# A change to a kernel

A Trainium2 kernel in Tile for eight cores. Each change is traced through the code before it is run; then its result is given, and at the end why.

## The reference

~~~python
import math
import jax, jax.numpy as jnp
from jax import lax
import numpy as np
D_MODEL = 1024
BATCH = 1
SEQ = 1024
DEPTH = 1
CHUNK = 64
Q_BLOCK = 128
SB_HEADS = 8
SB_HEAD_DIM = 64
SB_WIDTH = SB_HEADS * SB_HEAD_DIM
CA_HEADS = 8
CA_HEAD_DIM = 64
CA_WIDTH = CA_HEADS * CA_HEAD_DIM
CA_LEFT_CHUNKS = 8
CA_BAND = (CA_LEFT_CHUNKS + 1) * CHUNK
CA_PAD = CA_LEFT_CHUNKS * CHUNK
REL_CLIP = 128
N_REL = 2 * REL_CLIP + 1
IN_COLS = 3 * SB_WIDTH + 3 * CA_WIDTH + 2 * D_MODEL
PEER_HEADS = 8
PEER_N_KEYS = 128
PEER_N_EXPERTS = PEER_N_KEYS * PEER_N_KEYS
PEER_QUERY_DIM = 256
PEER_HALF = PEER_QUERY_DIM // 2
PEER_TOPK = 16
PEER_TOKEN_BLOCK = 128
RMS_EPS = 1e-6
NEG_INF = -1e30
kernel_name = "hybrid_stickbreak_chunkattn_peer"
def rmsnorm(x, g):
    xf = x.astype(jnp.float32)
    y = xf * lax.rsqrt(jnp.mean(xf * xf, axis=-1, keepdims=True) + RMS_EPS)
    return (y * g.astype(jnp.float32)).astype(x.dtype)
def split_in_proj(p):
    widths = (SB_WIDTH,) * 3 + (CA_WIDTH,) * 3 + (D_MODEL, D_MODEL)
    cuts = np.cumsum(widths)[:-1].tolist()
    return jnp.split(p, cuts, axis=-1)
def stick_breaking_attention(q, k, v):
    B, S, H, Dh = q.shape
    scale = 1.0 / math.sqrt(Dh)
    kf = k.astype(jnp.float32)
    vf = v.astype(jnp.float32)
    key_pos = jnp.arange(S)
    def one_block(i):
        start = i * Q_BLOCK
        qb = lax.dynamic_slice_in_dim(q, start, Q_BLOCK, axis=1).astype(jnp.float32)
        z = jnp.einsum('bqhd,bkhd->bhqk', qb, kf) * scale
        qpos = start + jnp.arange(Q_BLOCK)
        causal = (key_pos[None, :] < qpos[:, None])[None, None]
        log_1m = jnp.where(causal, jax.nn.log_sigmoid(-z), 0.0)
        after = lax.cumsum(log_1m, axis=3, reverse=True) - log_1m
        w = jnp.where(causal, jnp.exp(jax.nn.log_sigmoid(z) + after), 0.0)
        return jnp.einsum('bhqk,bkhd->bqhd', w, vf)
    out = lax.map(one_block, jnp.arange(S // Q_BLOCK))
    return jnp.moveaxis(out, 0, 1).reshape(B, S, H, Dh)
def chunked_rel_attention(q, k, v, rel_table):
    B, S, H, Dh = q.shape
    scale = 1.0 / math.sqrt(Dh)
    kp = jnp.pad(k, ((0, 0), (CA_PAD, 0), (0, 0), (0, 0)))
    vp = jnp.pad(v, ((0, 0), (CA_PAD, 0), (0, 0), (0, 0)))
    rel = jnp.arange(CHUNK)[:, None] + CA_PAD - jnp.arange(CA_BAND)[None, :]
    bias = rel_table.astype(jnp.float32)[:, jnp.clip(rel, -REL_CLIP, REL_CLIP) + REL_CLIP]
    def one_chunk(c):
        start = c * CHUNK
        qc = lax.dynamic_slice_in_dim(q, start, CHUNK, axis=1).astype(jnp.float32)
        kb = lax.dynamic_slice_in_dim(kp, start, CA_BAND, axis=1).astype(jnp.float32)
        vb = lax.dynamic_slice_in_dim(vp, start, CA_BAND, axis=1).astype(jnp.float32)
        s = jnp.einsum('bqhd,bkhd->bhqk', qc, kb) * scale + bias[None]
        valid = (start - CA_PAD + jnp.arange(CA_BAND)) >= 0
        s = jnp.where(valid[None, None, None, :], s, NEG_INF)
        p = jax.nn.softmax(s, axis=-1)
        return jnp.einsum('bhqk,bkhd->bqhd', p, vb)
    out = lax.map(one_chunk, jnp.arange(S // CHUNK))
    return jnp.moveaxis(out, 0, 1).reshape(B, S, H, Dh)
def peer_ffn(h, w_query, sub_keys, expert_u, expert_v):
    B, S, D = h.shape
    tokens = h.reshape(B * S // PEER_TOKEN_BLOCK, PEER_TOKEN_BLOCK, D)
    keys_f = sub_keys.astype(jnp.float32)
    def one_block(xb):
        xf = xb.astype(jnp.float32)
        q = (xb @ w_query).astype(jnp.float32).reshape(PEER_TOKEN_BLOCK, PEER_HEADS, 2, PEER_HALF)
        scores = jnp.einsum('thpc,hpnc->thpn', q, keys_f)
        top_v, top_i = lax.top_k(scores, PEER_TOPK)
        cand_v = (top_v[:, :, 0, :, None] + top_v[:, :, 1, None, :]).reshape(
            PEER_TOKEN_BLOCK, PEER_HEADS, PEER_TOPK * PEER_TOPK)
        cand_i = (top_i[:, :, 0, :, None] * PEER_N_KEYS + top_i[:, :, 1, None, :]).reshape(
            PEER_TOKEN_BLOCK, PEER_HEADS, PEER_TOPK * PEER_TOPK)
        best_v, best_pos = lax.top_k(cand_v, PEER_TOPK)
        expert_idx = jnp.take_along_axis(cand_i, best_pos, axis=-1)
        g = jax.nn.softmax(best_v, axis=-1)
        u = expert_u[expert_idx].astype(jnp.float32)
        a = jax.nn.gelu(jnp.einsum('thkd,td->thk', u, xf), approximate=False)
        vsel = expert_v[expert_idx].astype(jnp.float32)
        return jnp.einsum('thk,thkd->td', g * a, vsel).astype(xb.dtype)
    out = lax.map(one_block, tokens)
    return out.reshape(B, S, D)
def setup_float32(seed: int = 0) -> dict:
    key = jax.random.key(0)
    ks = jax.random.split(key, 16)
    f32 = jnp.float32
    nrm = lambda k, shape, s: jax.random.normal(k, shape, f32) * s
    return {
        "x": nrm(ks[0], (BATCH, SEQ, D_MODEL), 1.0),
        "norm_mix": 1.0 + nrm(ks[1], (DEPTH, D_MODEL), 0.02),
        "w_in": nrm(ks[2], (DEPTH, D_MODEL, IN_COLS), D_MODEL ** -0.5),
        "w_sb_proj": nrm(ks[3], (DEPTH, SB_WIDTH, D_MODEL), SB_WIDTH ** -0.5),
        "w_ca_proj": nrm(ks[4], (DEPTH, CA_WIDTH, D_MODEL), CA_WIDTH ** -0.5),
        "ca_rel_bias": nrm(ks[5], (DEPTH, CA_HEADS, N_REL), 0.5),
        "w_out": nrm(ks[6], (DEPTH, D_MODEL, D_MODEL), D_MODEL ** -0.5),
        "norm_ffn": 1.0 + nrm(ks[7], (DEPTH, D_MODEL), 0.02),
        "peer_w_query": nrm(ks[8], (DEPTH, D_MODEL, PEER_HEADS * PEER_QUERY_DIM), D_MODEL ** -0.5),
        "peer_sub_keys": nrm(ks[9], (DEPTH, PEER_HEADS, 2, PEER_N_KEYS, PEER_HALF), PEER_HALF ** -0.5),
        "peer_u": nrm(ks[10], (DEPTH, PEER_N_EXPERTS, D_MODEL), D_MODEL ** -0.5),
        "peer_v": nrm(ks[11], (DEPTH, PEER_N_EXPERTS, D_MODEL), 0.5),
        "norm_final": 1.0 + nrm(ks[12], (D_MODEL,), 0.02),
    }
def reference_float32(x, norm_mix, w_in, w_sb_proj, w_ca_proj, ca_rel_bias, w_out, norm_ffn,
              peer_w_query, peer_sub_keys, peer_u, peer_v, norm_final):
    B, S, _ = x.shape
    for layer in range(DEPTH):
        h = rmsnorm(x, norm_mix[layer])
        proj = h @ w_in[layer]
        q_sb, k_sb, v_sb, q_ca, k_ca, v_ca, gate_sb, gate_ca = split_in_proj(proj)
        sb4 = lambda t: t.reshape(B, S, SB_HEADS, SB_HEAD_DIM)
        ca4 = lambda t: t.reshape(B, S, CA_HEADS, CA_HEAD_DIM)
        o_sb = stick_breaking_attention(sb4(q_sb), sb4(k_sb), sb4(v_sb)).reshape(B, S, SB_WIDTH)
        o_ca = chunked_rel_attention(ca4(q_ca), ca4(k_ca), ca4(v_ca),
                                     ca_rel_bias[layer]).reshape(B, S, CA_WIDTH)
        br_sb = (o_sb.astype(x.dtype) @ w_sb_proj[layer]).astype(jnp.float32)
        br_ca = (o_ca.astype(x.dtype) @ w_ca_proj[layer]).astype(jnp.float32)
        merged = (jax.nn.sigmoid(gate_sb.astype(jnp.float32)) * br_sb
                  + jax.nn.sigmoid(gate_ca.astype(jnp.float32)) * br_ca)
        x = x + merged.astype(x.dtype) @ w_out[layer]
        h2 = rmsnorm(x, norm_ffn[layer])
        x = x + peer_ffn(h2, peer_w_query[layer], peer_sub_keys[layer],
                         peer_u[layer], peer_v[layer])
    return rmsnorm(x, norm_final)
_drawn_inputs = setup_float32
def setup_float32(seed=0):
    import zlib
    import numpy as np
    out = dict(_drawn_inputs(seed))
    spreads = {}
    factors = {}
    for name, (base, spread) in spreads.items():
        noise = np.random.default_rng([zlib.crc32(name.encode()), seed]).standard_normal(out[name].shape)
        drawn = base * np.exp(spread * noise) if base else spread * noise
        out[name] = __import__('jax').numpy.asarray(drawn.astype(out[name].dtype))
    for name, factor in factors.items():
        out[name] = (out[name] * factor).astype(out[name].dtype)
    return out
def setup_inputs():
    return {k: jnp.asarray(v).astype(jnp.bfloat16) for k, v in setup_float32(0).items()}
def reference(**inputs):
    out = reference_float32(**{k: v.astype(jnp.float32) for k, v in inputs.items()})
    return jax.tree.map(lambda v: v.astype(jnp.bfloat16), out)
~~~

## The kernel

This version passes the check below. Parts that the changes do not touch are left out, as marked.

~~~python
import concourse.bass as bass
from concourse import mybir
P = 128
BF = mybir.dt.bfloat16
F32 = mybir.dt.float32
I32 = mybir.dt.int32
ACT = mybir.ActivationFunctionType
OP = mybir.AluOpType
AX = mybir.AxisListType
GROUPS = [list(range(8))]
EPS = 1e-6
NEG = -1e30
RECTS = [(0, 1, 16), (1, 1, 8), (2, 2, 5), (4, 4, 3), (8, 8, 1)]
NCAND = sum(na * nb for _, na, nb in RECTS)
def input_shard_spec():
    ax = ("core_a", "core_b", "hbm")
    return {
        "peer_u": (None, ax, None),
        "peer_v": (None, ax, None),
        "ca_rel_bias": (None, ax, None),
    }
def kernel(tc, ins, outs):
    nc = tc.nc
    with tc.sbuf_pool(name="sb", bufs=1) as sb, tc.psum_pool(name="ps", bufs=1) as ps, tc.tile_pool(
        name="dr", bufs=1, space=bass.MemoryType.DRAM
    ) as dr:
        _body(tc, nc, sb, ps, dr, ins, outs)
class Arena:
    def __init__(self, pool):
        self.pool, self.top = pool, 0
    def take(self, nbytes):
        off = self.top
        self.top += (nbytes + 31) // 32 * 32
        return off
def _body(tc, nc, sb, ps, dr, ins, outs):
    V, S, T, G = nc.vector, nc.scalar, nc.tensor, nc.gpsimd
    arena = Arena(sb)
    def at(off, shape, dt, name):
        return sb.tile(shape, dt, name=name, offset=off)
    def new(shape, dt, name):
        n = 1
        for s in shape[1:]:
            n *= s
        return at(arena.take(n * mybir.dt.size(dt)), shape, dt, name)
    def bank(name, shape=None, dt=F32):
        return ps.tile(shape or [P, 512], dt, name=name, tag="bank", bufs=8)
    def sm(name, shape, dt):
        return bank(name, shape, dt)
    HF = [slice(0, 512), slice(512, 1024)]
    PE_, ACT_, DVE_ = mybir.EngineType.PE, mybir.EngineType.Activation, mybir.EngineType.DVE
    K = 1024
    A32 = arena.take(32 * K)
    B32 = arena.take(32 * K)
    C32 = arena.take(32 * K)
    D32 = arena.take(32 * K)
    E18 = arena.take(18 * K)
    F8 = arena.take(8 * K)
    H8 = arena.take(8 * K)
    R24 = arena.take(24 * K)
    epst = new([P, 2], F32, "epst")
    G.memset(epst[:], EPS)
    def sqrt_table():
        S.activation(out=epst[:, 1:2], in_=epst[:, 0:1], func=ACT.Sqrt)
    X4 = arena.take(4 * K)
    wz = at(X4 + 2 * K, [P, 512], BF, "wz")
    V.memset(wz[:], 0.0)
    def warm(n):
        pw = bank("warm")
        for _ in range(n):
            T.matmul(pw[:], lhsT=wz[:, 0:P], rhs=wz[:], start=True, stop=True)
    warm(6)
    sqrt_table()
    def const(name, base, pattern, cm, op, fill, init):
        t = new([P, P], BF, name)
        G.memset(t[:], init)
        G.affine_select(out=t[:], in_=t[:], pattern=pattern, compare_op=op, fill=fill, base=base, channel_multiplier=cm)
        return t
    ident = const("ident", 0, [[-1, P]], 1, OP.is_equal, 0.0, 1.0)
    flip = const("flip", -127, [[1, P]], 1, OP.is_equal, 0.0, 1.0)
    ntri = const("ntri", 0, [[-1, P]], 1, OP.is_ge, 0.0, -1.0)
    nones = new([P, P], BF, "nones")
    G.memset(nones[:], -1.0)
    iota_c = new([P, P, 4], BF, "iota_c")
    G.iota(iota_c[:], pattern=[[1, P], [0, 4]], base=0, channel_multiplier=0, allow_small_or_imprecise_dtypes=True)
    iota_n = new([P, P], I32, "iota_n")
    G.iota(iota_n[:], pattern=[[1, P]], base=0, channel_multiplier=0)
    iota_a = new([P, 16, 16], BF, "iota_a")
    G.iota(iota_a[:], pattern=[[1, 16], [0, 16]], base=0, channel_multiplier=0, allow_small_or_imprecise_dtypes=True)
    posc = new([P, NCAND], I32, "posc")
    off = 0
    for a0, na, nb in RECTS:
        G.iota(posc[:, off : off + na * nb], pattern=[[16, na], [1, nb]], base=a0 * 16, channel_multiplier=0)
        off += na * nb
    selz = new([P, 240], BF, "selz")
    G.memset(selz[:], 0.0)
    x = ins["x"]
    xs = at(A32, [P, 8, 1024], BF, "xs")
    xown = new([P, 1024], BF, "xown")
    w_in = ins["w_in"][0].rearrange("(k p) c -> p k c", p=P)
    wqkv = at(R24, [P, 8, 384], BF, "wqkv")
    wg = at(R24 + 6 * K, [P, 8, 256], BF, "wg")
    ed = dr.tile([1, 512], BF, name="ed")
    biasE = at(R24 + 16 * K, [P, 384], BF, "biasE")
# ... lines 104 to 112 left out
    for n in range(1, 4, 2):
        nc.sync.dma_start(out=xs[:, n, :], in_=x[0, n * P : (n + 1) * P, :])
    gain8 = new([16, P], BF, "gain8")
    nc.scalar.dma_start(out=gain8[0:8], in_=ins["norm_mix"][0].rearrange("(k p) -> k p", p=P))
    nc.scalar.dma_start(out=gain8[8:16], in_=ins["norm_ffn"][0].rearrange("(k p) -> k p", p=P))
# ... lines 118 to 122 left out
    for b in range(2):
        nc.sync.dma_start(
            out=wg[:, :, b * 128 : b * 128 + 128], in_=w_in[:, :, bass.ds(pid * 128 + 3072 + b * 1024, 128)]
        )
    src = bass.AP(tensor=ed.tensor, offset=ed.offset + 1, ap=[[1, P], [1, 384]])
# ... lines 128 to 130 left out
    for i in range(16):
        m = i if i < 12 else 17 - i
        off = F8 + m * 2 * K if m < 4 else B32 + 16 * K + (m - 4) * 2 * K
        un.append(at(off, [P, 1024], BF, "un"))
    def un_load(i):
        nc.sync.dma_start(out=un[i][:], in_=ins["peer_u"][0, i * P : (i + 1) * P, :])
    for i in range(8):
        un_load(i)
    wproj = at(C32, [P, 8, 1024], BF, "wproj")
    nc.sync.dma_start(out=wproj[0:64], in_=ins["w_sb_proj"][0].rearrange("(s d) n -> d s n", d=64))
    nc.sync.dma_start(out=wproj[64:128], in_=ins["w_ca_proj"][0].rearrange("(s d) n -> d s n", d=64))
    wout = at(C32 + 16 * K, [P, 8, 1024], BF, "wout")
    nc.sync.dma_start(out=wout[:], in_=ins["w_out"][0].rearrange("(k p) c -> p k c", p=P))
    for i in range(8, 12):
        un_load(i)
    keys = at(B32 + 8 * K, [P, 16, P], BF, "keys")
    nc.sync.dma_start(out=keys[:], in_=ins["peer_sub_keys"][0].rearrange("h p n c -> n (h p) c"))
    gmixf = new([P, 8], F32, "gmixf")
    gffnf = new([P, 8], F32, "gffnf")
    ssq = new([P, 12], F32, "ssq")
    rstd = new([P, 12], F32, "rstd")
    def sumsq(on_act, src_, col, rows=slice(0, P)):
        n = src_.shape[-1]
        junk = at(H8 + (4 if on_act else 6) * K, [P, 1024], BF, "junk")
        if on_act:
            S.activation(out=junk[rows, 0:n], in_=src_, func=ACT.Square, accum_out=ssq[rows, col : col + 1])
        else:
            V.tensor_tensor_reduce(
                out=junk[rows, 0:n], in0=src_, in1=src_, scale=1.0, scalar=0.0, op0=OP.mult, op1=OP.add,
                accum_out=ssq[rows, col : col + 1],
            )
    def rs(col, rows=slice(0, P)):
        r = rstd[rows, col : col + 1]
        S.activation(out=r, in_=ssq[rows, col : col + 1], func=ACT.Sqrt, scale=1.0 / 1024, bias=epst[rows, 0:1])
        V.reciprocal(r, r)
        return r
    hT = at(A32 + 16 * K, [P, 8, 1024], BF, "hT")
    qz = at(R24 + 10 * K, [P, 1024], BF, "qz")
    qc = at(X4, [P, 1024], BF, "qc")
    V.memset(qz[64:128], 0.0)
    V.memset(qc[0:64], 0.0)
    kT = at(R24 + 12 * K, [P, 1024], BF, "kT")
    vv = at(R24 + 14 * K, [P, 8, P], BF, "vv")
    def cp(on_act, out, in_):
        if on_act:
            S.activation(out=out, in_=in_, func=ACT.Copy)
        else:
            V.tensor_copy(out, in_)
    def fold(lo, hi, on_act=(2, 5, 7)):
        for k in range(8):
            if k in on_act:
                S.activation(out=wqkv[:, k, lo:hi], in_=wqkv[:, k, lo:hi], func=ACT.Copy, scale=gmixf[:, k : k + 1])
            else:
                V.tensor_scalar(wqkv[:, k, lo:hi], wqkv[:, k, lo:hi], gmixf[:, k : k + 1], None, OP.mult)
    def foldg():
        for k in range(8):
            if k in (2, 5, 7):
                S.activation(out=wg[:, k, :], in_=wg[:, k, :], func=ACT.Copy, scale=gmixf[:, k : k + 1])
            else:
                V.tensor_scalar(wg[:, k, :], wg[:, k, :], gmixf[:, k : k + 1], None, OP.mult)
    def qk(hf, blk, mid=None):
        pq = bank("pq")
        for k in range(8):
            if k == 4 and mid:
                mid()
            T.matmul(pq[:], lhsT=wqkv[:, k, blk * P : (blk + 1) * P], rhs=hT[:, k, HF[hf]], start=k == 0, stop=k == 7)
        return pq
    rbs = at(E18 + 9 * K, [P, 1024], F32, "rbs")
    rhl = new([P, 8], BF, "rhl")
    def scales(hf):
        c = slice(hf * 4, hf * 4 + 4)
        S.activation(out=rstd[:, c], in_=ssq[:, c], func=ACT.Sqrt, scale=1.0 / 1024, bias=epst[:, 0:1])
        V.reciprocal(rstd[:, c], rstd[:, c])
        V.tensor_copy(rhl[:, c], rstd[:, c])
        dg = at(E18 + (13 + hf) * K, [P, 4, P], BF, "dg")
        G.tensor_tensor(
            dg[:], ident[:].unsqueeze(1).to_broadcast([P, 4, P]), rhl[:, c].unsqueeze(2).to_broadcast([P, 4, P]), OP.mult
        )
        return dg
    def spread(hf, dg):
        rb = bank("rb", [P, 4, P])
        T.matmul(rb[:], lhsT=nones[:], rhs=dg[:], start=True, stop=True)
        S.activation(out=rbs[:, HF[hf]], in_=rb[:].rearrange("p n t -> p (n t)"), func=ACT.Copy)
    def qk_out(hf, blk, pq):
        for dst, r in ((kT, slice(0, P)),) if blk else ((qz, slice(0, 64)), (qc, slice(64, P))):
            V.scalar_tensor_tensor(dst[r, HF[hf]], pq[r], (-0.125, -1.0)[blk], rbs[r, HF[hf]], OP.mult, OP.mult)
    def vmm(hf, pv=None, ns=range(4)):
        pv = pv or bank("pv", [P, 4, P])
        for n in ns:
            for k in range(8):
                T.matmul(
                    pv[:, n, :], lhsT=hT[:, k, (hf * 4 + n) * P : (hf * 4 + n + 1) * P], rhs=wqkv[:, k, 256:384], start=k == 0, stop=k == 7
                )
        return pv
    def v_out(hf, pv):
        for n in range(4):
            m = hf * 4 + n
            if True:
                S.activation(out=vv[:, m, :], in_=pv[:, n, :], func=ACT.Copy, scale=rstd[:, m : m + 1])
    def xt(n):
        tp = bank("tp", [P, 8, P], BF)
        for k in range(8):
            T.transpose(tp[:, k, :], xs[:, n, k * P : (k + 1) * P], ident[:])
        return tp
    def xt_out(n, on_act, tp):
        cp(on_act, hT[:, :, n * P : (n + 1) * P], tp[:])
    def ss(n, on_act):
        sumsq(on_act, xs[:, n, :], n)
    keysT = new([P, 16, P], BF, "keysT")
    def keys_mm(i):
        tp = sm("tpk", [P, 8, P], BF)
        for k in range(8):
            T.transpose(tp[:, k, :], keys[:, i * 8 + k, :], ident[:])
        return tp
    UT = [at(D32 + i * 16 * K, [P, 8, 1024], BF, "UT") for i in range(2)]
    def u_mm(i):
        tp = sm("tpu", [P, 8, P], BF)
        for k in range(8):
            T.transpose(tp[:, k, :], un[i][:, k * P : (k + 1) * P], ident[:])
        return tp
    def u_out(i, on_act, tp):
        cp(on_act, UT[i // 8][:, :, (i % 8) * P : (i % 8 + 1) * P], tp[:])
    def u_transpose(i, on_act):
        u_out(i, on_act, u_mm(i))
    sp = at(E18, [P, 36 * P], BF, "sp")
    wst = at(E18 + 9 * K, [P, 36 * P], BF, "wst")
    sps = at(D32 + 16 * K, [P, 28 * P], BF, "sps")
    offs = [sum((8 - j) * P for j in range(kb)) for kb in range(8)]
    offr = [o - 8 * P for o in offs]
    def zmm(z, kb, h, stop, r=slice(0, P)):
        w = min(512, 1024 - kb * P - h * 512)
        c = kb * P + h * 512
        T.matmul(z[:, 0:w], lhsT=kT[r, kb * P : (kb + 1) * P], rhs=qz[r, c : c + w], start=True, stop=stop, skip_group_check=True)
        return w
    def causal(t, o):
        G.affine_select(
            out=t[:, o : o + P], in_=t[:, o : o + P], pattern=[[1, P]], compare_op=OP.is_gt, fill=0.0, base=0, channel_multiplier=-1
        )
    def halves(kb):
        return range(2 if kb < 4 else 1)
    graw = at(B32, [P, 3, 256], F32, "graw")
    rstdh = new([P, 5], F32, "rstdh")
    def bias_flip():
        pb = bank("pb", [P, 3, P])
        for b in range(3):
            T.matmul(pb[:, 2 - b, :], lhsT=biasE[:, b * P : (b + 1) * P], rhs=flip[:], start=True, stop=True)
        V.tensor_copy(biasq[:, 256:640], pb[:].rearrange("p b k -> p (b k)"))
        V.tensor_copy(biasq[:, 0:256].rearrange("p (b k) -> p b k", b=2), pb[:, 0:1, :].to_broadcast([P, 2, P]))
        V.memset(biasq[0:64, 576:640], NEG)
        V.memset(biasq[64:128, 0:64], NEG)
    def gate_mm(j):
        pg = bank("pg")
        for k in range(8):
            T.matmul(pg[:, 0:256], lhsT=hT[:, k, j * P : (j + 1) * P], rhs=wg[:, k, :], start=k == 0, stop=k == 7)
        return pg
    gs_ = at(B32 + 12 * K, [P, 8, 256], BF, "gsend")
    SIG = arena.take(4 * K)
    sig = at(SIG, [P, 8, 2, P], BF, "sig")
    def gate_send():
        with tc.collective(replica_groups=GROUPS, shared_outs=[sig[:]], sems=1) as cc:
            (rcv,) = cc.sems
            inc = cc.remote_dma_broadcast_einops(
                sig[:].rearrange("p r g c -> p r (g c)"), gs_[:], remote_sem=rcv, rearrange="R p S t -> S p R t"
            )
            cc.wait_inc(rcv, inc, acquire=[sig[:]])
    stat = new([P, 5, 8], F32, "stat")
    O = at(R24 + 20 * K, [P, 1024], BF, "O")
    d0 = D32 + 23 * K
    soff = [d0, d0 + 2560, B32 + 4 * K, R24, d0 + 5120, d0 + 7168, B32 + 4 * K + 2560, d0 + 8704]
    sf = [at(soff[j], [P, (min(7 - j, 4) + 1) * P], F32, "sf") for j in range(8)]
    pr = [at(H8 + (j % 3) * 1280, [P, 640], BF, "pr") for j in range(8)]
    prT = [at(H8 + 3840 + (j % 3) * 1280, [P, 5, P], BF, "prT") for j in range(8)]
    s4 = None
    def nblk(j):
        return min(7 - j, 4) + 1
    def ca_far():
        nonlocal s4
        s4 = bank("s4", [P, 4, P])
        for i in range(4):
            m = 7 - i
            T.matmul(s4[:, i, :], lhsT=qc[64:128, m * P : (m + 1) * P], rhs=kT[64:128, m * P : (m + 1) * P], start=True, stop=True)
    def ca_scores(j):
        n = 7 - j
        nb = nblk(j)
        w = min(nb, 4) * P
        c = (n - nb + 1) * P
        s = bank("s")
        T.matmul(s[:, 0:w], lhsT=qc[64:128, n * P : (n + 1) * P], rhs=kT[64:128, c : c + w], start=True, stop=True)
        return s
    def ca_max(j, s):
# ... lines 321 to 326 left out
        if nb == 5:
            V.tensor_tensor_reduce(
                out=sf[j][:, 512:640], in0=s4[:, j, :], in1=biasq[:, 512:640], scale=1.0, scalar=init, op0=OP.add, op1=OP.max, accum_out=m5
            )
            init = m5
        V.tensor_tensor_reduce(
            out=sf[j][:, 0:w], in0=s[:, 0:w], in1=biasq[:, b0 : b0 + w], scale=1.0, scalar=init, op0=OP.add, op1=OP.max, accum_out=m
        )
        V.tensor_scalar(nm, m, -1.0, None, OP.mult)
    def ca_exp(j):
        n = 7 - j
        S.activation(
            out=pr[j][:, 0 : nblk(j) * P], in_=sf[j][:, 0 : nblk(j) * P], func=ACT.Exp, bias=stat[:, 1, n : n + 1], accum_out=stat[:, 2, n : n + 1]
        )
    def ca_scale(j):
        n = 7 - j
        w = nblk(j) * P
        V.reciprocal(stat[:, 3, n : n + 1], stat[:, 2, n : n + 1])
        V.tensor_scalar(pr[j][:, 0:w], pr[j][:, 0:w], stat[:, 3, n : n + 1], None, OP.mult)
    def ca_transposes(j):
        pt = bank("pt", [P, 5, P], BF)
        for b in range(nblk(j)):
            T.transpose(pt[:, b, :], pr[j][:, b * P : (b + 1) * P], ident[:])
        return pt
    def ca_out(j):
        n = 7 - j
        nb = nblk(j)
        for b in range(nb):
            T.matmul(
                po[n // 4][64:128, n % 4 * P : (n % 4 + 1) * P],
                lhsT=vv[:, n - nb + 1 + b, 64:128],
                rhs=prT[j][:, b, :],
                start=b == 0,
                stop=b == nb - 1,
                skip_group_check=True,
            )
    def sb_logw(kb):
        o = offs[kb]
        zs = []
        for h in halves(kb):
            z = bank("zb")
            w = zmm(z, kb, h, False)
            lo = o + h * 512
            T.matmul(z[:, 0:w], lhsT=ntri[:], rhs=sp[:, lo : lo + w], start=False, stop=kb == 7, skip_group_check=True)
            if kb < 7:
                s0 = P if h == 0 else 0
                ro = offr[kb + 1] - P + h * 512
                T.matmul(z[:, s0:w], lhsT=nones[:], rhs=sps[:, ro + s0 : ro + w], start=False, stop=True, skip_group_check=True)
            zs.append((z, lo, w))
        return zs
    def sb_exp(zs):
        for z, lo, w in zs:
            S.activation(out=wst[:, lo : lo + w], in_=z[:, 0:w], func=ACT.Exp)
            if lo in offs:
                causal(wst, lo)
# ... lines 382 to 395 left out
    def sp_sums(kb):
        if kb:
            o, ro, w = offs[kb], offr[kb], 1024 - kb * P
            G.tensor_copy(sps[:, ro : ro + P], sp[:, o : o + P])
            if kb < 7:
                G.tensor_tensor(sps[:, ro + P : ro + w], sp[:, o + P : o + w], sps[:, offr[kb + 1] : offr[kb + 1] + w - P], OP.add)
    def pair(j):
        kb = 7 - j
        zs, sc = [], {}
        for h in halves(kb):
            z = bank("z")
            zs.append((z, zmm(z, kb, h, True, slice(0, 64))))
            if h == 0:
                if j == 0:
                    ca_far()
                else:
                    sc[j - 1] = ca_scores(j - 1)
            elif j == 7:
                sc[7] = ca_scores(7)
        return zs, sc
    def sp_act(kb, zs):
        for h, (z, n) in enumerate(zs):
            lo = offs[kb] + h * 512
            S.activation(out=sp[:, lo : lo + n], in_=z[:, 0:n], func=ACT.Softplus)
            if h == 0:
                causal(sp, lo)
    with tc.manual_schedule(engines={PE_, ACT_, DVE_}):
        t = {n: xt(n) for n in (1, 0)}
        t[3] = xt(3)
        tpw = bank("tpw", [P, 16], BF)
        T.transpose(tpw[:], gain8[:], ident[0:16, 0:16])
        t[2] = xt(2)
        ss(1, True)
# ... lines 429 to 432 left out
        xt_out(3, True, t[3])
        xt_out(2, False, t[2])
        fold(0, 128, (4, 7))
        q0 = qk(0, 0)
        V.tensor_copy(gffnf[:], tpw[:, 8:16])
        fold(128, 256, (4, 6, 7))
        ss(2, True)
        k0 = qk(0, 1)
        ss(3, False)
        fold(256, 384)
        dg0 = scales(0)
        t = [xt(n) for n in range(4, 8)]
        v0 = vmm(0)
        ss(4, True)
        ss(6, False)
        xt_out(4, False, t[0])
        ss(5, True)
        xt_out(5, False, t[1])
        xt_out(6, True, t[2])
        ss(7, True)
        xt_out(7, False, t[3])
        dg1 = scales(1)
        spread(0, dg0)
        q1 = qk(1, 0)
        qk_out(0, 0, q0)
        qk_out(0, 1, k0)
        S.activation(out=epst[:, 1:2], in_=epst[:, 0:1], func=ACT.Softplus)
        V.tensor_scalar(rstdh[:], rstd[:, 3:8], 0.5, None, OP.mult)
        k1 = qk(1, 1, lambda: spread(1, dg1))
        foldg()
        v_out(0, v0)
        qk_out(1, 0, q1)
        qk_out(1, 1, k1)
        bias_flip()
        v1 = vmm(1)
        late_gate = None
        def gate_raw():
            nonlocal late_gate
            if late_gate:
                g, pg = late_gate
                S.activation(out=graw[:, g, :], in_=pg[:, 0:256], func=ACT.Copy, scale=rstd[:, g : g + 1])
                late_gate = None
        ahead = [pair(0), pair(1)]
        for j in range(8):
            kb = 7 - j
            zs, sc_ = ahead.pop(0)
            sp_act(kb, zs)
            if j < 7:
                gate_raw()
            if j == 1:
                v_out(1, v1)
            sp_sums(kb)
            if 1 <= j < 7:
                ahead.append(pair(j + 1))
            g = {1: 0, 2: 1, 4: 2}.get(j)
            if g is not None:
                pg = gate_mm(g)
            elif j == 3:
                tu = u_mm(0)
            for i in sc_:
                ca_max(i, sc_[i])
            if g is not None:
                late_gate = (g, pg)
            elif j == 3:
                u_out(0, False, tu)
        po = [bank("po") for _ in range(2)]
        ca_exp(0)
        gate_raw()
        ca_scale(0)
        order = [6, 5, 4, 3, 2, 1, 0, 7]
        pgs = {}
        for j, kb in enumerate(order):
            if j < 7:
                ca_exp(j + 1)
            zs = sb_logw(kb)
            if j == 0:
                pgs = {i: gate_mm(i) for i in (3, 4, 5)}
            if j in (1, 2):
                pgs[j + 5] = gate_mm(j + 5)
            if j == 0:
                tu = u_mm(1)
            pt = ca_transposes(j)
            sb_exp(zs)
            V.tensor_copy(prT[j][:, 0 : nblk(j), :], pt[:, 0 : nblk(j), :])
            if j < 7:
                ca_scale(j + 1)
            if j == 0:
                u_out(1, False, tu)
            if j == 3:
                S.activation(out=gs_[:, 0:3, :], in_=graw[:], func=ACT.Tanh, scale=0.5)
            if j < 5:
                S.activation(out=gs_[:, j + 3, :], in_=pgs.pop(j + 3)[:, 0:256], func=ACT.Tanh, scale=rstdh[:, j : j + 1])
            if j == 4:
                gate_send()
            if j:
                ca_out(j - 1)
                sb_out(order[j - 1])
        ca_out(7)
        V.tensor_copy(O[:, 0:512], po[0][:])
        sb_out(7)
        S.activation(out=O[:, 512:1024], in_=po[1][:], func=ACT.Copy)
        sqrt_table()
    wq = [at(A32 + i * 16 * K, [P, 8, 1024], BF, "wq") for i in range(2)]
    wqd = ins["peer_w_query"][0].rearrange("(k p) c -> p k c", p=P)
    nc.sync.dma_start(out=wq[0][:], in_=wqd[:, :, 0:1024])
    Or = at(R24 + 22 * K, [P, 8, P], BF, "Or")
    with tc.collective(replica_groups=GROUPS, shared_outs=[Or[:]], sems=1) as cc:
        (rcv,) = cc.sems
        inc = cc.remote_dma_broadcast_einops(
            Or[:], O[:].rearrange("p (s t) -> p s t", s=8), remote_sem=rcv, rearrange="R p S t -> S p R t"
        )
        cc.wait_inc(rcv, inc, acquire=[Or[:]])
    for i in range(2, 7):
        u_transpose(i, i % 2 == 1)
    mg = [at(R24 + (4 + 2 * i) * K, [P, 1024], BF, "mg") for i in range(2)]
    mT = at(R24 + 8 * K, [P, 8, P], BF, "mT")
    py = [bank("py") for _ in range(2)]
    x2 = at(X4, [P, 1024], F32, "x2")
    hx = at(R24 + 18 * K, [P, 1024], BF, "hx2")
    h2o = at(R24 + 22 * K, [P, 8, P], BF, "h2o")
    msq = new([P, 1], F32, "msq")
    def first_half(rows=slice(0, P)):
        V.tensor_scalar(msq[rows], ssq[rows, 8:9], 1.0 / 1024, EPS, OP.mult, OP.add)
    def total_rs(rows=slice(0, P), col=9):
        r = rstd[rows, 10:11]
        S.activation(out=r, in_=ssq[rows, col : col + 1], func=ACT.Sqrt, scale=1.0 / 1024, bias=msq[rows])
        V.reciprocal(r, r)
        return r
    for i in range(12, 16):
        un_load(i)
    with tc.manual_schedule(engines={PE_, ACT_, DVE_}):
        br = []
        for hf in range(2):
            br.append([bank("brs"), bank("brc")])
            for s in range(8):
                for i in range(2):
                    T.matmul(
                        br[hf][i][:],
                        lhsT=Or[i * 64 : (i + 1) * 64, s, :],
                        rhs=wproj[i * 64 : (i + 1) * 64, s, HF[hf]],
                        start=s == 0,
                        stop=s == 7,
                    )
        def merge(hf):
            sl = HF[hf]
            for i in range(2):
                V.scalar_tensor_tensor(
                    mg[i][:, sl].rearrange("p (r c) -> p r c", c=P), sig[:, hf * 4 : hf * 4 + 4, i, :], 1.0,
                    br[hf][i][:].rearrange("p (r c) -> p r c", c=P), OP.add, OP.mult,
                )
            V.tensor_tensor(mg[0][:, sl], mg[0][:, sl], mg[1][:, sl], OP.add)
            tpm = bank("tpm", [P, 4, P], BF)
            for k in range(4):
                T.transpose(tpm[:, k, :], mg[0][:, (hf * 4 + k) * P : (hf * 4 + k + 1) * P], ident[:])
            S.activation(out=mT[:, hf * 4 : hf * 4 + 4, :], in_=tpm[:], func=ACT.Copy)
        def project(h, k0):
            for k in range(k0, k0 + 4):
                T.matmul(py[h][:], lhsT=mT[:, k, :], rhs=wout[:, k, HF[h]], start=k == 0, stop=k == 7)
        merge(0)
        u_transpose(7, True)
        nc.scalar.dma_start(out=wq[1][:], in_=wqd[:, :, 1024:2048])
        tu = u_mm(12)
        project(0, 0)
        merge(1)
        u_out(12, True, tu)
        project(1, 0)
        project(0, 4)
        project(1, 4)
        for hf in range(2):
            V.scalar_tensor_tensor(x2[:, HF[hf]], py[hf][:], 0.5, xown[:, HF[hf]], OP.mult, OP.add)
            sumsq(True, x2[:, HF[hf]], 8 + hf)
        first_half()
        u_transpose(8, False)
        r = total_rs()
        V.tensor_scalar(hx[:, HF[0]], x2[:, HF[0]], r, None, OP.mult)
        S.activation(out=hx[:, HF[1]], in_=x2[:, HF[1]], func=ACT.Copy, scale=r)
        um = [u_mm(9), u_mm(10)]
        km = [keys_mm(i) for i in range(2)]
        tp2 = []
        for k0, k1 in ((0, 4), (4, 6), (6, 8)):
            tp = bank("tp2", [P, k1 - k0, P], BF)
            for k in range(k0, k1):
                T.transpose(tp[:, k - k0, :], hx[:, k * P : (k + 1) * P], ident[:])
            if k1 < 8:
                V.tensor_tensor(h2o[:, k0:k1, :], tp[:], gffnf[:, k0:k1].unsqueeze(2).to_broadcast([P, k1 - k0, P]), OP.mult)
            else:
                for k in range(k0, k1):
                    S.activation(out=h2o[:, k, :], in_=tp[:, k - k0, :], func=ACT.Copy, scale=gffnf[:, k : k + 1])
        um.append(u_mm(11))
        for i in range(2):
            V.tensor_copy(keysT[:, i * 8 : i * 8 + 8, :], km[i][:])
        for i in range(3):
            u_out(9 + i, i != 1, um[i])
    x27 = at(SIG, [16, 1024], F32, "x27")
    nc.sync.dma_start(out=x27[:], in_=x2[112:128])
    h2 = at(E18, [P, 8, 1024], BF, "h2")
    with tc.collective(replica_groups=GROUPS, shared_outs=[h2[:]], sems=1) as cc:
        (rcv,) = cc.sems
        inc = cc.remote_dma_broadcast_einops(
            h2[:], h2o[:].rearrange("p k t -> p (k t)"), remote_sem=rcv, repeat="R p f -> S p R f"
        )
        cc.wait_inc(rcv, inc, acquire=[h2[:]])
    h2v = h2[:].rearrange("p r (k t) -> p r k t", k=8)
    sc = at(R24 + 8 * K, [P, 16, P], F32, "sc")
    def q_part(i):
        pq = bank("pqq", [P, 4, P])
        for h in range(4):
            for k in range(8):
                c = (i % 2 * 4 + h) * P
                T.matmul(pq[:, h, :], lhsT=wq[i // 2][:, k, c : c + P], rhs=h2o[:, k, :], start=k == 0, stop=k == 7)
        qh = at(R24 + i * K, [P, 4, P], BF, "qh")
        ql = at(R24 + 4 * K + i * K, [P, 4, P], BF, "ql")
        S.activation(out=qh[:], in_=pq[:], func=ACT.Copy)
        V.tensor_tensor(ql[:], pq[:], qh[:], OP.subtract)
        return qh, ql
    def score_part(i, q):
        psc = bank("psc", [P, 4, P])
        for h in range(4):
            for x_ in range(2):
# ... lines 652 to 659 left out
        )
    q_ = None
    for i in range(5):
        nq = q_part(i) if i < 4 else None
        if 1 <= i < 4:
            u_transpose(12 + i, True)
        if q_ is not None:
            score_part(i - 1, q_)
        q_ = nq
    av = at(B32, [P, 16, 1024], BF, "av")
    def u_block(i, hfs=(0, 1)):
        for hf in hfs:
            pu = bank("pu")
            for k in range(8):
                T.matmul(
                    pu[:],
                    lhsT=UT[i // 8][:, k, (i % 8) * P : (i % 8 + 1) * P],
                    rhs=h2v[:, hf * 4 : hf * 4 + 4, k, :],
                    start=k == 0,
                    stop=k == 7,
                )
            S.activation(out=av[:, i, HF[hf]], in_=pu[:], func=ACT.Gelu)
    top = new([P, 16, 16], F32, "top")
    for hp in range(16):
        tmp = at(R24 + (hp % 2) * 512, [P, P], F32, "tmpk")
# ... lines 685 to 688 left out
    tid2 = at(R24 + 20 * K, [P, 256, 2], BF, "tid2")
    V.tensor_scalar(tidx[:], top[:].bitcast(I32), 127, None, OP.bitwise_and)
    V.tensor_copy(tid2[:], tidx[:].rearrange("p h a -> p (h a)").unsqueeze(2).to_broadcast([P, 256, 2]))
    topv = top[:].rearrange("p (h s) a -> p h s a", s=2)
    cand = at(R24 + 1 * K, [P, 8, NCAND], F32, "cand")
    off = 0
    for a0, na, nb in RECTS:
        V.tensor_tensor(
            cand[:, :, off : off + na * nb].rearrange("p h (a b) -> p h a b", a=na),
            topv[:, :, 0, a0 : a0 + na].unsqueeze(3).to_broadcast([P, 8, na, nb]),
            topv[:, :, 1, 0:nb].unsqueeze(2).to_broadcast([P, 8, na, nb]),
            OP.add,
        )
        off += na * nb
    V.scalar_tensor_tensor(
        cand[:].bitcast(I32), cand[:].bitcast(I32), -256, posc[:].unsqueeze(1).to_broadcast([P, 8, NCAND]), OP.bitwise_and, OP.bitwise_or
    )
    best = new([P, 8, 16], F32, "best")
    for h in range(8):
        tmp = at(R24 + 3 * K + (h % 2) * 256, [P, NCAND], F32, "tmpc")
# ... lines 709 to 713 left out
    V.tensor_scalar(abi[:, :, 0, :], best[:].bitcast(I32), 240, 4, OP.bitwise_and, OP.logical_shift_right)
    V.tensor_scalar(abi[:, :, 1, :], best[:].bitcast(I32), 15, None, OP.bitwise_and)
    V.tensor_copy(abb[:], abi[:].rearrange("p h s k -> p (h s) k"))
    eq = at(R24 + 7 * K, [P, 16, 16, 16], BF, "eq")
# ... lines 718 to 720 left out
    eq2 = eq[:].rearrange("p h a (m z) -> p (h a) m z", z=2)
    V.tensor_tensor(eq2, eq2, tid2[:].unsqueeze(2).to_broadcast([P, 256, 8, 2]), OP.mult)
    for w in (8, 4, 2, 1):
        V.tensor_tensor(eq[:, :, 0:w, :], eq[:, :, 0:w, :], eq[:, :, w : 2 * w, :], OP.add)
    ge = at(R24 + 4 * K, [P, 8, 16], F32, "ge")
    gs = at(R24 + 4 * K + 512, [P, 8], F32, "gs")
    ijg = at(R24 + 15 * K, [P, 3, 8, 16], BF, "ijg")
    V.tensor_copy(ijg[:, 0:2].rearrange("p s h k -> p h s k"), eq[:, :, 0, :].rearrange("p (h s) k -> p h s k", s=2))
    V.tensor_tensor(ge[:], best[:], best[:, :, 0:1].to_broadcast([P, 8, 16]), OP.subtract)
    T3 = new([P, 3, P], BF, "T3")
    def router_end():
        S.activation(out=ge[:], in_=ge[:], func=ACT.Exp)
        V.tensor_reduce(out=gs[:], in_=ge[:], axis=AX.X, op=OP.add)
        V.reciprocal(gs[:], gs[:])
        V.tensor_tensor(ijg[:, 2], ge[:], gs[:].unsqueeze(2).to_broadcast([P, 8, 16]), OP.mult)
        tp = sm("tpg", [P, 3, P], BF)
        for i in range(3):
            T.transpose(tp[:, i, :], ijg[:, i].rearrange("p h k -> p (h k)"), ident[:])
        V.tensor_copy(T3[:], tp[:])
# ... lines 740 to 742 left out
    def w_onehots(q):
        base = H8 if q % 2 == 0 else R24 + 16 * K
        EJ = at(base, [P, 4, P, 4], BF, "EJ")
        EI = at(base + 4 * K, [P, 4, P, 4], BF, "EI")
        def tok(i):
            return T3[:, i, q * 16 : q * 16 + 16].rearrange("p (g t) -> p g t", g=4).unsqueeze(2).to_broadcast([P, 4, P, 4])
        V.tensor_tensor(EJ[:], tok(1), ic, OP.is_equal)
        V.tensor_tensor(EI[:], tok(0), ic, OP.is_equal)
        V.tensor_tensor(EI[:], EI[:], tok(2), OP.mult)
        return EJ, EI
    def w_build(q, E):
        EJ, EI = E
# ... lines 755 to 761 left out
        if s == 1:
            with tc.collective(replica_groups=GROUPS, shared_outs=[Wr[c][:]], sems=1) as cc:
# ... lines 764 to 769 left out
                )
                cc.wait_inc(rcv, inc, acquire=[Wr[c][:]])
    Vt = at(A32, [P, 16, 1024], BF, "Vt")
    vd = ins["peer_v"][0].rearrange("(i p) d -> p i d", p=P)
# ... lines 774 to 779 left out
    E = w_onehots(0)
    u_block(5, (1,))
    for i in range(6, 16):
        u_block(i)
        if 6 <= i < 14:
            w_build(i - 6, E)
            if i < 13:
                E = w_onehots(i - 5)
# ... lines 788 to 797 left out
    HQ = [slice(0, 512), slice(512, 896), slice(896, 1024)]
    A, Pre, acc = {}, {}, {}
    def pieces(q):
        return HQ if q == 7 else HF
    def weigh(q):
        c, s = q // 2, q % 2
        A[q] = at(D32 + (q % 4) * 4 * K, [P, 16, 8, 16], BF, "A")
        for lo, hi in ((0, 8), (8, 14), (14, 16)) if q == 0 else ((0, 16),):
            V.tensor_tensor(
                A[q][:, lo:hi].rearrange("p i r t -> p r i t"),
                Wr[c][:, :, lo:hi, s * 16 : s * 16 + 16],
                av[:, lo:hi].rearrange("p i (r t) -> p r i t", r=8)[:, :, :, q * 16 : q * 16 + 16],
                OP.mult,
            )
    def partial(q, h, mid=None):
        sl = pieces(q)[h]
        w = sl.stop - sl.start
        pp = bank("pp", [P, w])
        for i in range(16):
            if i == 8 and mid:
                mid()
            T.matmul(pp[:], lhsT=A[q][:, i].rearrange("p r t -> p (r t)"), rhs=Vt[:, i, sl], start=i == 0, stop=i == 15)
        Pse = at(R24 + q % 2 * 2 * K + sl.start * 2, [P, w], BF, "Pse")
        S.activation(out=Pse[:], in_=pp[:], func=ACT.Copy)
        return Pse
    def spread_out(cc, k, dst, src, **kw):
        inc = cc.remote_dma_broadcast_einops(dst, src, remote_sem=cc.sems[k], **kw)
        cc.wait_inc(cc.sems[k], inc, acquire=[dst])
    def pre_tile(q, h):
        sl = pieces(q)[h]
        Pre[q, h] = at(H8 + (q - 6) * 2 * K + sl.start * 2, [P, sl.stop - sl.start], BF, "Pre")
        return Pre[q, h]
    def send_pre(cc, k, q, h, Pse):
        spread_out(cc, k, Pre[q, h][:], Pse[:], rearrange="R (S t) d -> S (R t) d", sizes={"t": 16})
    def reduce_piece(q, h):
        sl = pieces(q)[h]
        row = q % 7 * 16
        acc[q, h] = bank("acc", [P, sl.stop - sl.start])
        T.matmul(acc[q, h][:], lhsT=selz[:, 112 - row : 240 - row], rhs=Pre[q, h][:], start=True, stop=True)
    def add_parts(rows, hf):
        sl = HF[hf]
        V.tensor_reduce(out=xg[rows, sl], in_=part[rows, :, sl].rearrange("p r d -> p d r"), axis=AX.X, op=OP.add)
        V.tensor_tensor(x2[rows, sl], x2[rows, sl], xg[rows, sl], OP.add)
    def squares(rows, g=None):
        for hf in range(2):
            sl = HF[hf]
            if g:
                V.tensor_tensor(x2[rows, sl], x2[rows, sl], acc[g, hf][rows], OP.add)
            sumsq(True, x2[rows, sl], 8 + hf, rows)
            V.tensor_tensor(xg[rows, sl], x2[rows, sl], gfin[rows, sl], OP.mult)
            if hf == 0:
                first_half(rows)
    def scale(rows):
        r = total_rs(rows)
        V.tensor_scalar(fin[rows], xg[rows], r, None, OP.mult)
    def residual7(h):
        sl = HQ[h]
        V.tensor_tensor(x27[:, sl], x27[:, sl], acc[7, h][0:16], OP.add)
        sumsq(True, x27[:, sl], 8 + h, slice(0, 16))
    def gain7(h):
        V.tensor_tensor(xg7[:, HQ[h]], x27[:, HQ[h]], gfin[0:16, HQ[h]], OP.mult)
    def mean7():
        V.scalar_tensor_tensor(msq[0:16], ssq[0:16, 9:10], 1.0 / 1024, msq[0:16], OP.mult, OP.add)
    def scale7():
        r = total_rs(slice(0, 16), 10)
        V.scalar_tensor_tensor(fin7[:, 0:512], x27[:, 0:512], r, gfin[0:16, 0:512], OP.mult, OP.mult)
        S.activation(out=fin7[:, 512:1024], in_=xg7[:, 512:1024], func=ACT.Copy, scale=r)
    def gather(cc, k, rows):
        spread_out(cc, k, fall[rows], fin[rows], repeat="R p f -> S p R f")
        nc.sync.dma_start(out=ov[rows], in_=fall[rows])
    G1, G2, G3 = slice(0, 64), slice(64, 96), slice(96, 112)
    S.activation(out=epst[:, 1:2], in_=av[:, 15, 1023:1024], func=ACT.Sqrt, scale=0.0, bias=epst[:, 0:1])
# ... lines 870 to 931 left out
~~~

## The check

Each version is built for the chip and then run in the instruction-level simulator with its race detector on. The run must end, and the outputs must be finite and agree with the reference within bounds. A version can fail by a data race, a semaphore race, a deadlock, NaN or inf, wrong values, a read of memory that it has not written, or a refusal by the build. The simulator fills memory that was never written with NaN and refuses most reads of bytes that still belong to an earlier tile. Tile gives a tile its slot at its first write; tiles of one tag take their slots in the order in which the code first writes them, while other ready work may be reordered; a deadlock over slots is found when the kernel is built.

## Change 1, to the kernel above

~~~diff
--- before.py
+++ after.py
@@ -564,12 +564,13 @@
         br = []
         for hf in range(2):
             br.append([bank("brs"), bank("brc")])
-            for s in range(8):
+            for r in range(4):
+              for s in range(8):
                 for i in range(2):
                     T.matmul(
-                        br[hf][i][:],
-                        lhsT=Or[i * 64 : (i + 1) * 64, s, :],
-                        rhs=wproj[i * 64 : (i + 1) * 64, s, HF[hf]],
+                        br[hf][i][:, r * P : (r + 1) * P],
+                        lhsT=wproj[i * 64 : (i + 1) * 64, s, (hf * 4 + r) * P : (hf * 4 + r + 1) * P],
+                        rhs=Or[i * 64 : (i + 1) * 64, s, :],
                         start=s == 0,
                         stop=s == 7,
                     )
~~~

### Trace

1. There is one hunk, in the second manual schedule, in the loop that fills `br`.
 - It adds `for r in range(4)` around `for s in range(8)`.
 - It narrows the output from `br[hf][i][:]` to `br[hf][i][:, r * P : (r + 1) * P]`.
 - It exchanges operands: `wproj` is now stationary, with columns `(hf * 4 + r) * P` onward, and `Or[i * 64 : (i + 1) * 64, s, :]` is now moving.
 - The tiles "brs" and "brc" (tag "bank", 8 slots), `Or` and `wproj` keep their declarations. No semaphore, DMA or tile is added.

2. Are the new nesting and shapes legal? The `for` lines stand at 12, 14 and 16 columns, so the body belongs to `i`. For hf=0, r=0, s=0, i=0, the stationary operand is `wproj[0:64, 0, 0:128]`, [64, 128]. The moving operand is `Or[0:64, 0, :]`, [64, 128], and the output is [128, 128]. A middle trip hf=0, r=2, i=1 takes rows 64:128 on both operands and columns 256:384. The last trip hf=1, r=3 takes columns (4+3)*128 = 896 to 1024, the end of `wproj`. Both operands start at the same partition, both are bf16 in SBUF, and the output is fp32 in one PSUM bank. This closes as legal.

3. Does the repeated `start` destroy a partial sum? In one bank, the first matmul of r=1 has `start=s == 0` and clears the written bits of the whole 2 KiB bank. The Trainium skill's PSUM page says that this clears bits and not data, and that the harm falls on a group which is still open. Block r=0 got its `stop=s == 7` before r=1 begins, because r is outside s. Within r=1, s=1 to 7 find bits set for columns 128:256 by s=0 and add. The two interleaved groups i=0 and i=1 go to separate tiles, "brs" and "brc". No sum is lost.

4. Do two row tiles write one bank at once? i=0 uses array rows 0-63 and i=1 rows 64-127, and the PSUM page warns about different row tiles writing one bank. `br[hf].append`-style sharing does not occur: `[bank("brs"), bank("brc")]` gives each i its own bank, and all four banks of the two halves are live together. This closes.

5. Are the sources written in time? `Or` is acquired by `cc.wait_inc(rcv, inc, acquire=[Or[:]])` and `wproj` was loaded in two DMAs, rows 0:64 and 64:128. Each is read under the same tile as before, so Tile's dependencies cover the new reads. Slot order is unaffected, since the first writes of the four "brs" and "brc" tiles keep their order. Matmul count rises from 32 to 128, which costs time only.

6. What does the result now mean? A matmul gives lhsT.T @ rhs. Previously lhsT was `Or`, [d, token], so partition p of `br[hf][i]` was token p, and free position r*128+c was output column (hf*4+r)*128+c. Now lhsT is the weight, so partition p is output column (hf*4+r)*128+p and free position r*128+t is token t. Each 128x128 block is the transpose of the former one. Does a reader expect that?

7. The reader is `merge`. It multiplies `sig[:, hf * 4 : hf * 4 + 4, i, :]` plus 1.0 by `br[hf][i][:].rearrange("p (r c) -> p r c", c=P)`. The layout of `sig` follows from the gate: `gate_mm` uses `hT[:, k, j * P : (j + 1) * P]` as lhsT, so partitions are tokens and free positions are gate columns. `gate_send` rearranges "R p S t -> S p R t", which keeps p as token and puts the source core's column block in R. So `sig[p, r, i, c]` is the gate of token p, column c. Element p=3, r=0, c=5 now multiplies the gate of token 3, column 5 by the branch value of token 5, column 3. The hunk does not touch `sig`.

8. Could a later line undo it? `merge` still runs `T.transpose(tpm[:, k, :], mg[0][...], ident[:])`, so `mT` receives [token, column] blocks. `project` then uses `lhsT=mT[:, k, :]` with `rhs=wout[:, k, HF[h]]`, whose partitions are columns of the merged vector. The contraction therefore runs over tokens against rows of `w_out`. Neither the gate pairing nor this contraction matches the reference. The result enters `x2` with factor 0.5 beside `xown`, then `hx`, the router and the final output.

9. The shapes all remain 128 by 128 per block, so nothing refuses. Every column of the banks is written, and the values are ordinary finite sums, so no NaN arises. The left-out lines do not stand between `br` and `project`. The forecast is a run that ends, with finite outputs that are wrong because the branch projections are transposed while `merge`, its transposes and `project` still expect tokens on partitions.

Verdict before the run: it gives wrong values (chance of passing: 2 in 100).

### Result

The version gave wrong values.

~~~text
AssertionError: relative error 5.132085e-01 > 2e-2
assert 0.5132085018740743 < 0.02
~~~

## Trying a fix

Steps 6 to 8 found it: `br` holds [column, token], while `merge` gates it with token-major `sig` and transposes again, giving 0.513 against 0.02. The repair must transpose each gate block before the product and write `mT` directly; reverting the matmuls would undo the change.

~~~diff
--- before.py
+++ after.py
@@ -577,14 +577,18 @@
         def merge(hf):
             sl = HF[hf]
+            tpm = bank("tpm", [P, 8, P], BF)
             for i in range(2):
-                V.scalar_tensor_tensor(
-                    mg[i][:, sl].rearrange("p (r c) -> p r c", c=P), sig[:, hf * 4 : hf * 4 + 4, i, :], 1.0,
-                    br[hf][i][:].rearrange("p (r c) -> p r c", c=P), OP.add, OP.mult,
-                )
-            V.tensor_tensor(mg[0][:, sl], mg[0][:, sl], mg[1][:, sl], OP.add)
-            tpm = bank("tpm", [P, 4, P], BF)
-            for k in range(4):
-                T.transpose(tpm[:, k, :], mg[0][:, (hf * 4 + k) * P : (hf * 4 + k + 1) * P], ident[:])
-            S.activation(out=mT[:, hf * 4 : hf * 4 + 4, :], in_=tpm[:], func=ACT.Copy)
+                for k in range(4):
+                    T.transpose(tpm[:, i * 4 + k, :], sig[:, hf * 4 + k, i, :], ident[:])
+            for i in range(2):
+                cp(i == 1, mg[i][:, sl].rearrange("p (r t) -> p r t", t=P), tpm[:, i * 4 : i * 4 + 4, :])
+            for i in range(2):
+                V.scalar_tensor_tensor(mg[i][:, sl], mg[i][:, sl], 1.0, br[hf][i][:], OP.add, OP.mult)
+            V.tensor_tensor(
+                mT[:, hf * 4 : hf * 4 + 4, :],
+                mg[0][:, sl].rearrange("p (r t) -> p r t", t=P),
+                mg[1][:, sl].rearrange("p (r t) -> p r t", t=P),
+                OP.add,
+            )
         def project(h, k0):
             for k in range(k0, k0 + 4):
~~~

Gate and branch now both have columns on partitions and tokens along the row, and `mT` gets the blocks `project` contracts. `tpm` holds 8*128 bf16, exactly 2 KiB, and keeps its place among the eight slots. No SBUF is added, since `mg` holds the turned gates and is updated in place. The new risk is TensorE reading `sig` and the in-place product; the acquire and Tile's dependencies should cover both. Chance of passing: 90 in 100.

The patched version passed the check.

The pass confirms that turned gates and blocks written straight into `mT` match what `project` contracts; the patched version was not run on a chip. The patch cures the fault and keeps the exchanged matmuls. It gives up economy: 16 gate transposes replace 8 of the merged vector. "The repair must transpose each gate block" is too strong: exchanging the operands in `gate_mm`, with the `rstd` scaling then along the row, is another place to mend.

## Why change 1 failed

The rule, from the Trainium skill's TensorE page, is that a matmul computes `lhsT.T @ rhs`, so exchanging the two operands exchanges the partition and free axes of each output block.

Before the change, `Or` as `lhsT` put tokens on the partitions of `br`, as `hT` as `lhsT` does in `gate_mm`, so gate and branch agreed. A chip would compute the same wrong product, since the fault is arithmetic.

The trace in hindsight. The forecast was right, and steps 6 to 8 decided it. The recount holds: 2\*8\*2 = 32 matmuls before and 2\*4\*8\*2 = 128 after, and hf=1, r=3 ends at column 1024. Step 3 is sound because r=0 is complete before r=1 clears its bits. The patched version leaves the changed matmul loop as it was, with the same order of `start` and `stop` in each bank, so its pass also settles for the simulator the doubts of steps 2 to 5.

To carry over. When a change exchanges `lhsT` and `rhs` of a matmul whose output blocks are square, follow the transposed result to every elementwise partner, transpose and later contraction, because the shapes will not object.
